# A change to a kernel

A Trainium2 kernel in Tile for eight cores. Each change is traced through the code before it is run; then its result is given, and at the end why.

## The inputs

From the reference program:

~~~python
D_MODEL = 1024
BATCH = 1
SEQ = 256
DEPTH = 2
N_MIXERS = 2
N_SSD_LAYERS = (DEPTH + 1) // 2
N_SC_LAYERS = DEPTH // 2
RMS_EPS = 1e-5
D_FF = 2816
SSD_EXPAND = 2
SSD_D_INNER = SSD_EXPAND * D_MODEL
SSD_HEAD_DIM = 64
SSD_N_HEADS = SSD_D_INNER // SSD_HEAD_DIM
SSD_N_GROUPS = 4
SSD_HEADS_PER_GROUP = SSD_N_HEADS // SSD_N_GROUPS
SSD_D_STATE = 128
SSD_CONV_W = 4
SSD_CHUNK = 128
SSD_CONV_DIM = SSD_D_INNER + 2 * SSD_N_GROUPS * SSD_D_STATE
SSD_IN_DIM = SSD_D_INNER + SSD_CONV_DIM + SSD_N_HEADS
SSD_DT_MIN = 1e-3
SSD_DT_MAX = 1e-1
SC_CONV_W = 3
kernel_name = "hybrid_ssd_shortconv_macaron"
_drawn_inputs = setup_float32
def setup_float32(seed: int = 0) -> dict:
    key = jax.random.key(0)
    ks = jax.random.split(key, 20)
    f32 = jnp.float32
    nrm = lambda k, shape, fan_in: jax.random.normal(k, shape, f32) * (fan_in ** -0.5)
    x = jax.random.normal(ks[0], (BATCH, SEQ, D_MODEL), f32)
    norm_w = 1.0 + 0.01 * jax.random.normal(ks[1], (DEPTH, 3, D_MODEL), f32)
    ffn_w_gate = nrm(ks[2], (DEPTH, 2, D_MODEL, D_FF), D_MODEL)
    ffn_w_up = nrm(ks[3], (DEPTH, 2, D_MODEL, D_FF), D_MODEL)
    ffn_w_down = nrm(ks[4], (DEPTH, 2, D_FF, D_MODEL), D_FF)
    ssd_w_in = nrm(ks[5], (N_SSD_LAYERS, D_MODEL, SSD_IN_DIM), D_MODEL)
    ssd_conv_w = nrm(ks[6], (N_SSD_LAYERS, SSD_CONV_W, SSD_CONV_DIM), SSD_CONV_W)
    ssd_conv_b = 0.01 * jax.random.normal(ks[7], (N_SSD_LAYERS, SSD_CONV_DIM), f32)
    dt0 = jnp.exp(jax.random.uniform(ks[8], (N_SSD_LAYERS, SSD_N_HEADS), f32)
                  * (math.log(SSD_DT_MAX) - math.log(SSD_DT_MIN)) + math.log(SSD_DT_MIN))
    ssd_dt_bias = dt0 + jnp.log(-jnp.expm1(-dt0))
    ssd_a_log = jnp.log(jax.random.uniform(ks[9], (N_SSD_LAYERS, SSD_N_HEADS), f32, 1.0, 16.0))
    ssd_d = 1.0 + 0.1 * jax.random.normal(ks[10], (N_SSD_LAYERS, SSD_N_HEADS), f32)
    ssd_norm_w = 1.0 + 0.01 * jax.random.normal(ks[11], (N_SSD_LAYERS, SSD_D_INNER), f32)
    ssd_w_out = nrm(ks[12], (N_SSD_LAYERS, SSD_D_INNER, D_MODEL), SSD_D_INNER)
    sc_w_in = nrm(ks[13], (N_SC_LAYERS, D_MODEL, 3 * D_MODEL), D_MODEL)
    sc_conv_w = nrm(ks[14], (N_SC_LAYERS, SC_CONV_W, D_MODEL), SC_CONV_W)
    sc_w_out = nrm(ks[15], (N_SC_LAYERS, D_MODEL, D_MODEL), D_MODEL)
    final_norm_w = 1.0 + 0.01 * jax.random.normal(ks[16], (D_MODEL,), f32)
    return {"x": x, "norm_w": norm_w, "ffn_w_gate": ffn_w_gate, "ffn_w_up": ffn_w_up,
            "ffn_w_down": ffn_w_down, "ssd_w_in": ssd_w_in, "ssd_conv_w": ssd_conv_w,
            "ssd_conv_b": ssd_conv_b, "ssd_dt_bias": ssd_dt_bias, "ssd_a_log": ssd_a_log,
            "ssd_d": ssd_d, "ssd_norm_w": ssd_norm_w, "ssd_w_out": ssd_w_out,
            "sc_w_in": sc_w_in, "sc_conv_w": sc_conv_w, "sc_w_out": sc_w_out,
            "final_norm_w": final_norm_w}
def setup_float32(seed=0):
    import zlib
    import numpy as np
    out = dict(_drawn_inputs(seed))
    spreads = {}
    factors = {'norm_w': 2.96,
     'ssd_conv_b': 4.222,
     'ssd_norm_w': 21.238,
     'final_norm_w': 32.724,
     'ssd_d': 8.0}
    for name, (base, spread) in spreads.items():
        noise = np.random.default_rng([zlib.crc32(name.encode()), seed]).standard_normal(out[name].shape)
        drawn = base * np.exp(spread * noise) if base else spread * noise
        out[name] = __import__('jax').numpy.asarray(drawn.astype(out[name].dtype))
    for name, factor in factors.items():
        out[name] = (out[name] * factor).astype(out[name].dtype)
    return out
def setup_inputs():
    return {k: jnp.asarray(v).astype(jnp.bfloat16) for k, v in setup_float32(0).items()}
~~~

## The kernel

This version passes the check below. Parts that the changes do not touch are left out, as marked.

~~~python
from concourse import mybir
import concourse.bass as bass
BF = mybir.dt.bfloat16
F32 = mybir.dt.float32
ALU = mybir.AluOpType
ACTF = mybir.ActivationFunctionType
ET = mybir.EngineType
D = 1024
FL = 352
EPS = 1e-5
SHARD = ("core_a", "core_b", "hbm")
def input_shard_spec():
    return {
# ... lines 14 to 17 left out
        "ssd_norm_w": (None, SHARD),
# ... lines 19 to 21 left out
        "sc_conv_w": (None, None, SHARD),
        "sc_w_out": (None, SHARD, None),
    }
def kernel(tc, ins, outs):
# ... lines 26 to 32 left out
    ):
        K = Kern(tc, nc, ins, outs, wp, cp, xp, sp, pp)
        K.build()
class Kern:
# ... lines 37 to 45 stand in the diff
        wp, cp = self.wp, self.cp
        self.wf = {}
        for i in range(4):
            self.wf[i] = (wp.tile([128, 8 * FL + 32], BF, name=f"wg{i}"), wp.tile([128, 8 * FL + 32], BF, name=f"wu{i}"),
                          wp.tile([128, 3, D], BF, name=f"wd{i}"))
        self.w_dt = wp.tile([128, 8, 4], BF, name="w_dt")
        self.w_xi = wp.tile([128, 8, 512], BF, name="w_xi")
# ... lines 53 to 57 left out
        self.stage2 = cp.tile([21, 128], BF, name="stage2")
# ... lines 59 to 61 left out
        self.xs = {(h, j): cp.tile([128, D], BF, name=f"xs{h}{j}") for h in range(2) for j in range(2)}
        self.xs_n = {0: 0, 1: 0}
    def ffn_pieces(self, i):
        ins, S = self.ins, self.nc.sync
        a, b = i // 2, i % 2
        g, u, d = self.wf[i]
        gs = ins["ffn_w_gate"][a, b].rearrange("(k p) f -> p k f", p=128)
        us = ins["ffn_w_up"][a, b].rearrange("(k p) f -> p k f", p=128)
        ds_ = ins["ffn_w_down"][a, b]
# ... lines 71 to 78 left out
    def loads_early(self):
        nc, ins, xp = self.nc, self.ins, self.xp
        V = nc.vector
        x = ins["x"]
        self.xin = {h: xp.tile([128, D], BF, name=f"x0_{h}") for h in range(2)}
        nc.sync.dma_start(out=self.xin[0][:], in_=x[0, 0:128, :])
        nc.scalar.dma_start(out=self.stage[:], in_=ins["norm_w"].rearrange("a b (k p) -> (a b k) p", p=128))
        f0 = self.ffn_pieces(0)
        for p in f0[0:2]:
            p()
        nc.sync.dma_start(out=self.xin[1][:], in_=x[0, 128:256, :])
# ... lines 90 to 96 stand in the diff
        V.memset(self.brow[:], 0.0)
        for h in range(2):
# ... lines 99 to 111 stand in the diff
        pid, S = self.pid_sp, nc.sync
        win = ins["ssd_w_in"][0].rearrange("(k p) f -> p k f", p=128)
        gsp = (pid // 2) * 128
        S.dma_start(out=self.w_dt[:], in_=win[:, :, bass.ds(pid * 4 + 5120, 4)])
        S.dma_start(out=self.w_xi[:, :, 256:384], in_=win[:, :, bass.ds(gsp + 4096, 128)])
        S.dma_start(out=self.w_xi[:, :, 384:512], in_=win[:, :, bass.ds(gsp + 4608, 128)])
        cb = ins["ssd_conv_b"]
        for j, n in enumerate(("ssd_dt_bias", "ssd_a_log", "ssd_d")):
            S.dma_start(out=self.h4[:, j, :], in_=ins[n][0:1, :].to_broadcast([128, 4]))
        S.dma_start(out=self.brow[0:1, 0:256], in_=cb[:, bass.ds(pid * 256, 256)])
        S.dma_start(out=self.brow[0:1, 256:384], in_=cb[:, bass.ds(gsp + 2048, 128)])
        S.dma_start(out=self.brow[0:1, 384:512], in_=cb[:, bass.ds(gsp + 2560, 128)])
        scw = ins["sc_w_in"][0].rearrange("(k p) f -> p k f", p=128)
        f1, f2, f3 = self.ffn_pieces(1), self.ffn_pieces(2), self.ffn_pieces(3)
        sc = [lambda j=j: S.dma_start(out=self.w_sc[:, :, j * 128:(j + 1) * 128],
                                      in_=scw[:, :, bass.ds(pid * 128 + j * 1024, 128)]) for j in range(3)]
        self.queue = {
            ("send", 0, 0): [lambda: S.dma_start(out=self.w_xi[:, :, 0:256], in_=win[:, :, bass.ds(pid * 256 + 2048, 256)])],
            ("gath", 0, 0): [lambda: S.dma_start(out=self.w_z[:], in_=win[:, :, bass.ds(pid * 256, 256)])],
            ("send", 0, 1): [lambda: S.dma_start(out=self.w_so[:], in_=ins["ssd_w_out"][0].rearrange("(m p) f -> p m f", p=128))],
# ... lines 132 to 139 left out
            ("gath", 2, 1): [lambda: S.dma_start(out=self.w_sco[:], in_=ins["sc_w_out"][0])],
            ("send", 3, 0): f3[0:2],
            ("gath", 3, 0): f3[2:3],
            ("send", 3, 1): f3[3:4] + f3[5:6],
# ... lines 144 to 149 stand in the diff
    def consts_early(self):
        nc, cp = self.nc, self.cp
        V, P = nc.vector, nc.gpsimd
        identf = cp.tile([128, 128], F32, name="identf")
        P.memset(identf[:], 0.0)
        P.affine_select(out=identf[:], in_=identf[:], compare_op=ALU.not_equal, fill=1.0,
# ... lines 156 to 162 left out
        self.ident = cp.tile([128, 128], BF, name="ident")
        self.ident32 = cp.tile([128, 128], F32, name="ident32")
        self.identf = identf
    def consts_ident(self):
        V = self.nc.vector
        V.tensor_copy(self.ident[:], self.identf[:])
        V.tensor_scalar(self.ident32[:], self.identf[:], 32.0, None, ALU.mult)
    def consts_mid(self):
        nc, cp = self.nc, self.cp
        V, P = nc.vector, nc.gpsimd
        self.sel1 = cp.tile([128, 128], BF, name="sel1")
        self.selh = cp.tile([128, 128], BF, name="selh")
        self.selr = cp.tile([128, 128], BF, name="selr")
        for t in (self.sel1, self.selh, self.selr):
            V.memset(t[:], 0.0)
        with nc.allow_low_precision("one-hot sum"):
            V.tensor_reduce(out=self.sel1[:, 0:16], in_=self.ident.rearrange("p (r t) -> p t r", t=16),
                            axis=mybir.AxisListType.X, op=ALU.add)
        V.tensor_scalar(self.selh[:, 0:16], self.sel1[:, 0:16], 0.5, None, ALU.mult)
        V.tensor_copy(self.selr[:, 0:16], self.ident[:, 0:16])
        self.triu = cp.tile([128, 128], F32, name="triu")
        P.memset(self.triu[:], 1.0)
        P.affine_select(out=self.triu[:], in_=self.triu[:], compare_op=ALU.is_ge, fill=0.0,
                        base=0, pattern=[[1, 128]], channel_multiplier=-1)
        self.mneg = cp.tile([128, 128], BF, name="mneg")
        P.memset(self.mneg[:], 0.0)
        P.affine_select(out=self.mneg[:], in_=self.mneg[:], compare_op=ALU.is_ge, fill=-1e30,
# ... lines 190 to 192 left out
        P.memset(self.xpad[:], 0.0)
        P.memset(self.xapad[:], 0.0)
    def consts_norm(self):
        nc, cp = self.nc, self.cp
        ps = self.pp.tile([128, 48], BF, name="msc", tag="R1")
        nc.tensor.transpose(ps[:], self.stage[:], self.ident[0:48, 0:48])
# ... lines 199 to 201 left out
    def consts_cols(self):
        nc, cp = self.nc, self.cp
        V = nc.vector
        ps = self.pp.tile([128, 22], BF, name="msc2", tag="R1")
        nc.tensor.transpose(ps[:, 0:21], self.stage2[:], self.ident[0:21, 0:21])
        self.cols2 = cp.tile([128, 24], F32, name="cols2")
        V.tensor_copy(self.cols2[:, 0:21], ps[:, 0:21])
# ... lines 209 to 220 stand in the diff
        self.h4f = cp.tile([128, 3, 4], F32, name="h4f")
        V.tensor_copy(self.h4f[:], self.h4[:])
        self.dh = cp.tile([128, 4], F32, name="dh")
# ... lines 224 to 228 left out
        self.na = cp.tile([128, 4], F32, name="na")
        A.activation(self.na[:], self.h4f[:, 1, :], ACTF.Exp)
# ... lines 231 to 233 left out
        for e in range(2):
            V.tensor_tensor(out=pb[:, :, e, :], in0=idv[:, :, 0, :], in1=idv[:, :, 1, :], op=ALU.add)
        self.triub = cp.tile([128, 128], BF, name="triub")
        V.tensor_copy(self.triub[:], self.triu[:])
    def consts_late(self):
        for k in range(3):
            self.nc.vector.tensor_scalar(self.cds[:, k, :], self.ident[:], self.cols2[:, 16 + k:17 + k], None, ALU.mult)
    def scale_wso(self, m, eng):
        w, c = self.w_so[:, m, :], self.cols2[:, 19 + m:20 + m]
        if eng == "A":
            self.nc.scalar.activation(w, w, ACTF.Copy, scale=c)
        else:
            self.nc.vector.tensor_scalar(w, w, c, None, ALU.mult)
    def warm(self, n, tag):
        T = self.nc.tensor
        ps = self.pp.tile([128, 128], F32, name="warm", tag=tag)
        for _ in range(n):
            T.matmul(ps[:], self.ones_b[:], self.ones_b[:], start=True, stop=True)
    def T(self, h, i):
        self.T_sq(h, i)
        self.T_pe(h, i)
        self.T_ev(h, i)
    def T_sq(self, h, i):
        if i > 0:
            self.cc.wait_inc(*self.pend_x.pop(h), acquire=[self.xin[h][:]])
        self.sq_act(h)
        self.sq_inv(h)
    def sq_act(self, h):
        nc, sp = self.nc, self.sp
# ... lines 263 to 265 left out
    def sq_inv(self, h):
        nc, sp = self.nc, self.sp
        iv = sp.tile([128, 1], F32, name="inv", tag=f"inv{h}")
        st = sp.tile([128, 1], F32, name="sst", tag=f"sst{h}")
# ... lines 270 to 272 left out
    def T_pe(self, h, i):
        nc, sp, pp = self.nc, self.sp, self.pp
        xin = self.xin[h]
        pz = pp.tile([128, 2, 128], BF, name="xTz_ps", tag="R0")
        p0 = pp.tile([128, 4, 128], BF, name="xT0_ps", tag="xt0")
        p1 = pp.tile([128, 2, 128], BF, name="xT1_ps", tag="xt1")
        for k in range(8):
            out = pz[:, k, :] if k < 2 else p0[:, k - 2, :] if k < 6 else p1[:, k - 6, :]
            nc.tensor.transpose(out, xin[:, k * 128:(k + 1) * 128], self.ident[:])
        self.tp[h] = (pz, p0, p1)
    def T_ev(self, h, i):
        nc, sp, pp = self.nc, self.sp, self.pp
        xin = self.xin[h]
        pz, p0, p1 = self.tp[h]
        xT = sp.tile([128, 8, 128], BF, name="xT", tag=f"xT{h}")
        for k in (0, 2, 4):
            src = pz[:] if k == 0 else p0[:, k - 2:k, :]
            nc.vector.tensor_tensor(out=xT[:, k:k + 2, :], in0=src,
                                    in1=self.nw[:, i, k:k + 2].unsqueeze(2).to_broadcast([128, 2, 128]), op=ALU.mult)
        for k in (6, 7):
            nc.scalar.activation(xT[:, k, :], p1[:, k - 6, :], ACTF.Copy, scale=self.nw[:, i, k:k + 1])
        self.xT[h] = xT
    def IB(self, h):
        self.IB_dg(h)
        self.IB_mm(h)
    def IB_dg(self, h):
        self.dg = self.sp.tile([128, 128], F32, name="dg", tag="dg")
        self.nc.vector.tensor_scalar(self.dg[:], self.ident32[:], self.inv[h][:], None, ALU.mult)
    def IB_mm(self, h):
        nc, sp, pp = self.nc, self.sp, self.pp
        ib = pp.tile([128, 128], F32, name="ib", tag="xt1")
        nc.tensor.matmul(ib[:], self.ones32[:], self.dg[:], start=True, stop=True)
        ibs = sp.tile([128, 128], F32, name="ibs", tag=f"ibs{h}")
        nc.scalar.copy(ibs[:], ib[:])
        self.ib[h] = ibs
    KO = tuple(range(8))
    def proj(self, out, w, c0, xT):
        for j, k in enumerate(self.KO):
            self.nc.tensor.matmul(out, w[:, k, c0:c0 + 128], xT[:, k, :], start=j == 0, stop=j == 7)
    def fproj(self, out, w, c0, xT):
        for j, k in enumerate(self.KO):
            self.nc.tensor.matmul(out, w[:, k * FL + c0:k * FL + c0 + 128], xT[:, k, :], start=j == 0, stop=j == 7)
# ... lines 315 to 325 stand in the diff
        gs = sp.tile([128, 3, 128], F32, name="gs", tag="gs")
        nc.vector.tensor_tensor(out=gs[:], in0=self.gp[:], in1=self.ib[h].unsqueeze(1).to_broadcast([128, 3, 128]), op=ALU.mult)
        sg = sp.tile([128, 3, 128], F32, name="sg", tag="sg")
        nc.scalar.activation(sg[:], gs[:], ACTF.Silu)
        self.sg[h] = sg
    def upp(self, h, f):
        nc, sp, pp = self.nc, self.sp, self.pp
        u = self.wf[f][1]
        u01 = pp.tile([128, 2, 128], F32, name="u01", tag="Y")
        u2 = pp.tile([128, 128], F32, name="u2", tag="D1")
        for m in range(2):
            self.fproj(u01[:, m, :], u, m * 128, self.xT[h])
        self.fproj(u2[:], u, 256, self.xT[h])
# ... lines 339 to 345 stand in the diff
    def down(self, h, f, step):
        aT, wd = self.aT[h], self.wf[f][2]
        self.out_mm([(aT[:, 0, :], wd[:, 0, :]), (aT[:, 1, :], wd[:, 1, :]), (aT[0:96, 2, :], wd[0:96, 2, :])])
    def outproj(self, h, step, pairs, extra=None):
        self.out_mm(pairs)
        self.out_ev(h, step, extra)
    def out_mm(self, pairs):
        nc, pp = self.nc, self.pp
        n = len(pairs)
        self.dp = [pp.tile([128, 512], F32, name=f"dp{j}", tag=f"D{j}") for j in range(2)]
        for j in range(2):
            for q, (a, wt) in enumerate(pairs):
                nc.tensor.matmul(self.dp[j][:], a, wt[:, j * 512:(j + 1) * 512], start=q == 0, stop=q == n - 1)
    def out_ev(self, h, step, extra=None):
# ... lines 360 to 367 stand in the diff
            nc.vector.tensor_tensor(out=pay[:, D + 1:D + 2], in0=ex, in1=pay[:, D:D + 1], op=ALU.subtract)
        rv = self.rbuf[step, h]
        s = self.sems.pop()
        inc = self.cc.remote_dma_broadcast_einops(rv[:], pay, remote_sem=s, rearrange="R (S t) f -> S (R t) f")
        self.pend_r[h] = (s, inc)
        self.release(("send", step, h), last)
    def gnorm(self, h):
        nc, sp, pp = self.nc, self.sp, self.pp
        rv = self.rbuf[1, h]
        self.cc.wait_inc(*self.pend_r.pop(h), acquire=[rv[:]])
        pr = pp.tile([128, 1], F32, name="pr", tag="xt1")
        for e in range(2):
            nc.tensor.matmul(pr[:], self.pairm[:], rv[:, D + e:D + e + 1], start=e == 0, stop=e == 1)
        st = sp.tile([128, 1], F32, name="gst", tag="gst")
        nc.vector.tensor_scalar(st[:], pr[:], float(512 * EPS), 1.0 / 512, ALU.add, ALU.mult)
        iv = sp.tile([128, 1], F32, name="giv", tag="giv")
        nc.gpsimd.tensor_tensor(out=iv[:], in0=st[:], in1=self.mhalf[:], op=ALU.pow)
        self.giv = iv
    def gsel(self):
        nc, sp, iv = self.nc, self.sp, self.giv
        self.sels = sp.tile([128, 128], BF, name="sels", tag="sels")
        nc.vector.tensor_scalar(self.sels[:], self.sel1[:], iv[:], None, ALU.mult)
# ... lines 390 to 416 stand in the diff
        self.pend_x[h] = (s, inc)
        self.xin[h] = xb
# ... lines 419 to 426 stand in the diff
            for m in range(2):
# ... lines 428 to 454 stand in the diff
        V.scalar_tensor_tensor(out=dt[:], in0=self.dvv[:], scalar=0.0, in1=l1[:], op0=ALU.max, op1=ALU.add)
        ac = sp.tile([128, 4], F32, name="ac", tag="ac")
        V.scalar_tensor_tensor(out=ac[:], in0=dt[:], scalar=-1.0, in1=self.na[:], op0=ALU.mult, op1=ALU.mult)
        ah = sp.tile([128, 2, 4], BF, name="ah", tag=f"ah{h}")
        V.tensor_copy(ah[:, 0, :], ac[:])
        V.tensor_tensor(out=self.up[:, 2:4, lo:lo + 128], in0=self.xb[:], in1=ibb, op=ALU.mult)
        V.tensor_tensor(out=ah[:, 1, :], in0=ac[:], in1=ah[:, 0, :], op=ALU.subtract)
        hd = sp.tile([128, 4], F32, name="hd", tag=f"hd{h}")
        V.tensor_scalar(hd[:], dt[:], 0.5, None, ALU.mult)
        V.tensor_tensor(out=self.up[:, 0:2, lo:lo + 128], in0=xx[:], in1=ibb, op=ALU.mult)
        self.hd[h], self.ah[h] = hd, ah
    def ssd2a(self, h):
        nc, sp, pp = self.nc, self.sp, self.pp
        V, A, T = nc.vector, nc.scalar, nc.tensor
        ah = self.ah[h]
        cs = pp.tile([128, 4], F32, name="cs", tag="xt1")
        for e in range(2):
            T.matmul(cs[:], self.triub[:], ah[:, e, :], start=e == 0, stop=e == 1)
        ab = pp.tile([128, 4, 128], F32, name="ab", tag="R1" if h else "D0")
        for q in range(4):
            for e in range(2):
                T.matmul(ab[:, q, :], ah[:, e, q:q + 1].to_broadcast([128, 128]), self.triub[:],
# ... lines 477 to 479 left out
        if h == 1:
            self.E = sp.tile([128, 4, 128], BF, name="E", tag="E")
            A.activation(self.E[:], ab[:], ACTF.Exp)
        else:
            self.de = sp.tile([128, 4], F32, name="de", tag="de")
            V.tensor_tensor(out=self.de[:], in0=ab[:, :, 127], in1=self.nacs[:], op=ALU.add)
        self.abp = ab
    def ssd2b(self, h):
        nc, sp, pp = self.nc, self.sp, self.pp
        V, A, T = nc.vector, nc.scalar, nc.tensor
        o = h * 128
        ab, nacs = self.abp, self.nacs
        bc = pp.tile([128, 2, 128], F32, name="bcp", tag="X")
# ... lines 493 to 497 left out
        xc = pp.tile([128, 256], F32, name="xc", tag="Y")
        for c in range(2):
            for k in range(4):
                T.matmul(xc[:, c * 128:(c + 1) * 128], self.up[:, c, o + k:o + k + 128], self.cdx[:, k, c, :],
                         start=(c == 0 and k == 0), stop=False, skip_group_check=True)
        T.matmul(xc[:], self.ones_b[:], self.brow[:, 0:256], start=False, stop=True, skip_group_check=True)
        L = sp.tile([128, 4, 128], BF, name="L", tag="L")
        bt = sp.tile([128, 2, 128], F32, name="bt", tag="bt")
        xt = sp.tile([128, 256], F32, name="xt", tag="xt")
        A.activation(bt[:], bc[:], ACTF.Tanh, scale=0.5)
        for q in range(2):
            A.activation(L[:, q, :], ab[:, q, :], ACTF.Exp, bias=nacs[:, q:q + 1])
        if h == 0:
            self.B2 = self.cp.tile([128, 2, 2, 128], BF, name="B2")
        V.scalar_tensor_tensor(out=self.B2[:, h], in0=bt[:], scalar=1.0, in1=bc[:], op0=ALU.add, op1=ALU.mult)
        A.activation(xt[:], xc[:], ACTF.Tanh, scale=0.5)
        for q in range(2, 4):
            A.activation(L[:, q, :], ab[:, q, :], ACTF.Exp, bias=nacs[:, q:q + 1])
        if h == 0:
            self.dec = sp.tile([128, 4], F32, name="dec", tag="dec")
            A.activation(self.dec[:], self.de[:], ACTF.Exp)
        x2 = sp.tile([128, 4, 64], F32, name="x2", tag="x2")
        V.scalar_tensor_tensor(out=x2.rearrange("p a b -> p (a b)"), in0=xt[:], scalar=1.0, in1=xc[:], op0=ALU.add, op1=ALU.mult)
        self.Lm, self.x2 = L, x2
    def ssd3(self, h):
        nc, sp, pp = self.nc, self.sp, self.pp
        V, A, T = nc.vector, nc.scalar, nc.tensor
        xT, ib, L, x2, hd = self.xT[h], self.ib[h], self.Lm, self.x2, self.hd[h]
        nb = 1 + h
        cbp = pp.tile([128, nb, 128], F32, name="cbp", tag="X")
        zp = pp.tile([128, 2, 128], F32, name="zp", tag="R0")
        self.proj(zp[:, 0, :], self.w_z, 0, xT)
        for b in range(nb):
            T.matmul(cbp[:, b, :], self.B2[:, b, 0, :], self.B2[:, h, 1, :], start=True, stop=True)
        self.proj(zp[:, 1, :], self.w_z, 128, xT)
        cb = sp.tile([128, nb, 128], BF, name="cb", tag=f"cb{h}")
        A.activation(cb[:], cbp[:], ACTF.Copy, scale=0.25)
# ... lines 535 to 556 stand in the diff
        xD, M = self.xD, self.M
        yp = pp.tile([128, 2, 128], F32, name="yp", tag="Y")
        for p in range(2):
            T.matmul(yp[:, p, :], xD[:, 2 * p:2 * p + 2, :].rearrange("p a b -> p (a b)"), self.ident[:], start=True, stop=False)
            for e in range(2):
                if h == 1:
                    T.matmul(yp[:, p, :], self.xapad[:, p, e, :], self.Mo[:, 2 * p + e, :], start=False, stop=False)
                T.matmul(yp[:, p, :], self.xpad[:, h, p, e, :], M[:, 2 * p + e, :], start=False, stop=e == 1)
        z2 = sp.tile([128, 2, 128], F32, name="z2", tag="z2")
        V.scalar_tensor_tensor(out=z2[:], in0=self.zt[:], scalar=1.0, in1=self.zs[:], op0=ALU.add, op1=ALU.mult)
        gT = sp.tile([128, 2, 128], BF, name="gT", tag=f"gT{h}")
        V.scalar_tensor_tensor(out=gT[:], in0=yp[:], scalar=0.5, in1=z2[:], op0=ALU.mult, op1=ALU.mult)
        gq = sp.tile([128, 2, 128], BF, name="gq", tag=f"gq{h}")
        V.tensor_tensor(out=gq[:], in0=gT[:], in1=gT[:], op=ALU.mult)
        self.gT[h], self.gq[h] = gT, gq
    def xap(self):
        for e in range(2):
            self.nc.vector.tensor_tensor(out=self.xapad[:, :, e, e * 64:e * 64 + 64], in0=self.xpad[:, 0, :, e, e * 64:e * 64 + 64],
                                         in1=self.dec[:, e::2].unsqueeze(2).to_broadcast([128, 2, 64]), op=ALU.mult)
    def ssd5(self, h):
# ... lines 577 to 583 stand in the diff
        self.outproj(h, 1, [(gT[:, p, :], self.w_so[:, p, :]) for p in range(2)], extra=rowsq)
    def SC_a(self, h):
# ... lines 586 to 597 stand in the diff
        V.tensor_tensor(out=t1[:], in0=self.sc12[:], in1=ib.unsqueeze(1).to_broadcast([128, 2, 128]), op=ALU.mult)
        V.tensor_tensor(out=self.cup[:, 2 + h * 128:2 + h * 128 + 128], in0=t1[:, 0, :], in1=t1[:, 1, :], op=ALU.mult)
        self.bg = sp.tile([128, 128], F32, name="sct0", tag="sct0")
        V.tensor_tensor(out=self.bg[:], in0=self.sc0[:], in1=ib[:], op=ALU.mult)
    def SC_b(self, h, o, i):
        nc, sp, pp = self.nc, self.sp, self.pp
        c0 = h * 128
        vp = pp.tile([128, 128], F32, name="vp", tag="X")
        for k in range(3):
            nc.tensor.matmul(vp[:], self.cds[:, k, :], self.cup[:, c0 + k:c0 + k + 128], start=k == 0, stop=k == 2)
# ... lines 608 to 614 stand in the diff
        xin = self.xin[h]
        C = 576
        self.cc.wait_inc(*self.pend_x.pop(h), acquire=[xin[:]])
        s1 = sp.tile([128, 1], F32, name="ss1", tag=f"ss1{h}")
        s2 = sp.tile([128, 1], F32, name="ss2", tag=f"ss2{h}")
        j1 = sp.tile([128, D], BF, name="j1", tag="j1")
        nc.scalar.activation(j1[:, 0:C], xin[:, 0:C], ACTF.Square, accum_out=s1[:])
        V.scalar_tensor_tensor(out=j1[:, C:], in0=xin[:, C:], scalar=1.0, in1=xin[:, C:],
                               op0=ALU.mult, op1=ALU.mult, accum_out=s2[:])
        xl = sp.tile([128, 8, 128], BF, name="xl", tag="xT0").rearrange("p a b -> p (a b)").bitcast(F32)
        xr = sp.tile([128, 8, 128], BF, name="xr", tag="xT1").rearrange("p a b -> p (a b)").bitcast(F32)
        P.tensor_tensor(out=xr[:, 0:384], in0=xin[:, 640:1024], in1=self.fw[:, 640:1024], op=ALU.mult)
        st = sp.tile([128, 1], F32, name="sst", tag=f"sst{h}")
        V.tensor_scalar(st[:], s1[:], s2[:], float(D * EPS), ALU.add, ALU.add)
        iv = sp.tile([128, 1], F32, name="inv", tag=f"inv{h}")
        P.tensor_tensor(out=iv[:], in0=st[:], in1=self.mhalf[:], op=ALU.pow)
        V.tensor_tensor(out=xl, in0=xin[:, 0:512], in1=self.fw[:, 0:512], op=ALU.mult)
        V.tensor_tensor(out=xr[:, 384:512], in0=xin[:, 512:640], in1=self.fw[:, 512:640], op=ALU.mult)
        y = sp.tile([128, D + 2], BF, name="yo", tag=f"pay{h}")[:, 0:D]
        V.tensor_scalar(y[:, 0:512], xl, iv[:], None, ALU.mult)
        nc.scalar.activation(y[:, 640:1024], xr[:, 0:384], ACTF.Copy, scale=iv[:])
# ... lines 636 to 647 stand in the diff
        for st in range(6):
            for h in range(2):
                w = D + (2 if st == 1 else 0)
                self.rbuf[st, h] = xp.tile([128, w], BF, name=f"rb{st}{h}")
                self.gbuf[st, h] = xp.tile([128, D], BF, name=f"gb{st}{h}")
                shared += [self.rbuf[st, h][:], self.gbuf[st, h][:]]
# ... lines 654 to 659 left out
    def program(self):
        nc = self.nc
        A = nc.scalar
        self.consts_early()
        self.loads_early()
        A.preload_act_table_set("silu_and_others")
# ... lines 666 to 762 stand in the diff
~~~

## The check

Each version is built for the chip and then run in the instruction-level simulator with its race detector on. The run must end, and the outputs must be finite and agree with the reference within bounds. A version can fail by a data race, a semaphore race, a deadlock, NaN or inf, wrong values, a read of memory that it has not written, or a refusal by the build. The simulator fills memory that was never written with NaN and refuses most reads of bytes that still belong to an earlier tile. Tile gives a tile its slot at its first write; tiles of one tag take their slots in the order in which the code first writes them, while other ready work may be reordered; a deadlock over slots is found when the kernel is built. The race detector takes semaphore waits and drains, with what follows from them, as order. Queue order serves between TensorE's matmuls and transposes, except in the row-tile case below; on another engine it does not order a compute instruction's write after an earlier compute instruction's read, whatever the distance. It also counts as data races, when nothing orders them, two engines on one PSUM bank and 32-partition quadrant, reads included; two matmuls from different row tiles of one tiling mode into one bank and quadrant; and two Pool instructions in which different Q7 cores both read or both write the same 16 partitions, the cores being counted from each operand's start partition. A wait on an engine's compute instruction covers its earlier compute instructions. Most reads of SBUF or PSUM bytes last written under another tensor's name are refused, padding included.

## Change 1, to the kernel above

~~~diff
--- before.py
+++ after.py
@@ -37,9 +37,9 @@
     def __init__(self, tc, nc, ins, outs, wp, cp, xp, sp, pp):
         self.tc, self.nc, self.ins, self.outs = tc, nc, ins, outs
         self.wp, self.cp, self.xp, self.sp, self.pp = wp, cp, xp, sp, pp
-    def after(self, inst, anchor):
-        if anchor is not None:
-            self.tc.add_manual_dep(inst.ins, anchor.ins.name,
+    def after(self, inst, anchors):
+        for a in anchors:
+            self.tc.add_manual_dep(inst.ins, a.ins.name,
                                    mybir.DependencyInfo(mybir.DependencyClass.Sync, mybir.DependencyReason.SCHED_ONLY),
                                    reason="keep the DMA queues free for the exchanges")
     def alloc(self):
@@ -90,7 +90,7 @@
         for p in f0[2:]:
             p()
         self.pid_sp = nc.sync.partition_id()
-        pid_pl = nc.gpsimd.partition_id()
+        self.pid_pl = pid_pl = nc.gpsimd.partition_id()
         for h in range(2):
             V.memset(self.xs[h, 0][:], 0.0)
         self.consts_ident()
@@ -99,13 +99,6 @@
             V.memset(self.xs[h, 1][:], 0.0)
         for h in range(2):
             nc.gpsimd.dma_start(out=self.xs[h, 0][0:16, :], in_=x[0, bass.ds(pid_pl * 16 + h * 128, 16), :])
-        gpl = (pid_pl // 2) * 128
-        cw, st, P = ins["ssd_conv_w"][0], self.stage2, nc.gpsimd
-        P.dma_start(out=st[0:8, :], in_=cw[:, bass.ds(pid_pl * 256, 256)].rearrange("k (c p) -> k c p", p=128))
-        P.dma_start(out=st[8:12, :], in_=cw[:, bass.ds(gpl + 2048, 128)])
-        P.dma_start(out=st[12:16, :], in_=cw[:, bass.ds(gpl + 2560, 128)])
-        P.dma_start(out=st[16:19, :], in_=ins["sc_conv_w"][0])
-        P.dma_start(out=st[19:21, :], in_=ins["ssd_norm_w"].rearrange("a (m p) -> (a m) p", p=128))
         for g, u, _ in self.wf.values():
             V.memset(g[:, 8 * FL:], 0.0)
             V.memset(u[:, 8 * FL:], 0.0)
@@ -144,6 +137,14 @@
             ("gath", 3, 1): f3[4:5],
             ("send", 4, 0): [lambda: S.dma_start(out=self.fw[:], in_=ins["final_norm_w"][:].unsqueeze(0).to_broadcast([128, D]))],
         }
+    def loads_rows(self):
+        gpl = (self.pid_pl // 2) * 128
+        cw, st, P = self.ins["ssd_conv_w"][0], self.stage2, self.nc.gpsimd
+        P.dma_start(out=st[0:8, :], in_=cw[:, bass.ds(self.pid_pl * 256, 256)].rearrange("k (c p) -> k c p", p=128))
+        P.dma_start(out=st[8:12, :], in_=cw[:, bass.ds(gpl + 2048, 128)])
+        P.dma_start(out=st[12:16, :], in_=cw[:, bass.ds(gpl + 2560, 128)])
+        P.dma_start(out=st[16:19, :], in_=self.ins["sc_conv_w"][0])
+        P.dma_start(out=st[19:21, :], in_=self.ins["ssd_norm_w"].rearrange("a (m p) -> (a m) p", p=128))
     def release(self, key, anchor):
         for p in self.queue.pop(key, []):
             self.after(p(), anchor)
@@ -209,12 +210,15 @@
         self.cdx = cp.tile([128, 4, 2, 128], BF, name="cdx")
         self.cdb = cp.tile([128, 4, 2, 128], BF, name="cdb")
         self.cds = cp.tile([128, 3, 128], BF, name="cds")
-    def consts_diag(self):
+    def consts_diag(self, part):
         V, A = self.nc.vector, self.nc.scalar
-        for k in range(4):
+        for k in range(2 * part, 2 * part + 2):
             for c in range(2):
-                V.tensor_scalar(self.cdb[:, k, c, :], self.ident[:], self.cols2[:, 8 + 4 * c + k:9 + 4 * c + k], None, ALU.mult)
                 A.activation(self.cdx[:, k, c, :], self.ident[:], ACTF.Copy, scale=self.cols2[:, k * 2 + c:k * 2 + c + 1])
+        if part == 0:
+            for k in range(4):
+                for c in range(2):
+                    V.tensor_scalar(self.cdb[:, k, c, :], self.ident[:], self.cols2[:, 8 + 4 * c + k:9 + 4 * c + k], None, ALU.mult)
     def consts_ssd(self):
         nc, cp = self.nc, self.cp
         V, A = nc.vector, nc.scalar
@@ -315,11 +319,13 @@
     def gate(self, h, f):
         gp = self.pp.tile([128, 3, 128], F32, name="gp", tag="X")
         g = self.wf[f][0]
+        self.IB_dg(h)
         for k in range(8):
+            if k == 6:
+                self.IB_mm(h)
             for m in range(3):
                 self.nc.tensor.matmul(gp[:, m, :], g[:, k * FL + m * 128:k * FL + m * 128 + 128], self.xT[h][:, k, :],
                                       start=k == 0 and m == 0, stop=k == 7, skip_group_check=True)
-        self.IB(h)
         self.gp = gp
     def silu(self, h):
         nc, sp = self.nc, self.sp
@@ -339,7 +345,8 @@
         si = sp.tile([128, 3, 128], F32, name="si", tag="si")
         aT = sp.tile([128, 3, 128], BF, name="aT", tag=f"aT{h}")
         V = nc.vector
-        V.tensor_tensor(out=si[:], in0=self.sg[h][:], in1=self.ib[h].unsqueeze(1).to_broadcast([128, 3, 128]), op=ALU.mult)
+        V.tensor_tensor(out=si[:, 0:2, :], in0=self.sg[h][:, 0:2, :], in1=self.ib[h].unsqueeze(1).to_broadcast([128, 2, 128]), op=ALU.mult)
+        V.tensor_tensor(out=si[:, 2, :], in0=self.sg[h][:, 2, :], in1=self.ib[h][:], op=ALU.mult)
         V.tensor_tensor(out=aT[:, 0:2, :], in0=u01[:], in1=si[:, 0:2, :], op=ALU.mult)
         V.tensor_tensor(out=aT[:, 2, :], in0=u2[:], in1=si[:, 2, :], op=ALU.mult)
         self.aT[h] = aT
@@ -360,8 +367,8 @@
         nc, sp = self.nc, self.sp
         w = D + (2 if extra is not None else 0)
         pay = sp.tile([128, D + 2], BF, name="pay", tag=f"pay{h}")[:, 0:w]
-        nc.vector.tensor_copy(pay[:, 0:512], self.dp[0][:])
-        last = nc.scalar.copy(pay[:, 512:1024], self.dp[1][:])
+        last = [nc.vector.tensor_copy(pay[:, 0:512], self.dp[0][:]),
+                nc.scalar.copy(pay[:, 512:1024], self.dp[1][:])]
         if extra is not None:
             ex = extra()
             nc.vector.tensor_copy(pay[:, D:D + 1], ex)
@@ -390,27 +397,39 @@
     def red(self, h, step):
         self.red_mm(h, step)
         self.red_ev(h, step)
-    def red_mm(self, h, step):
+    def red_pre(self, h, full=False):
+        nc, pp = self.nc, self.pp
+        xo = self.xs[h, self.xs_n[h]]
+        rp1 = pp.tile([128, 512], F32, name="rp1", tag="R1")
+        nc.tensor.matmul(rp1[:], self.selr[:], xo[:, 512:1024], start=True, stop=False)
+        self.pre[h] = rp1
+    def red_mm(self, h, step, act=False):
         nc, pp = self.nc, self.pp
         rv = self.rbuf[step, h]
-        xo = self.xs[h, self.xs_n[h]]
         sel = self.sel1 if step == 4 else self.selh
-        rp = [pp.tile([128, 512], F32, name=f"rp{q}", tag=f"R{q}") for q in range(2)]
-        nc.tensor.matmul(rp[1][:], self.selr[:], xo[:, 512:1024], start=True, stop=False)
+        if h not in self.pre:
+            self.red_pre(h)
+        rp0 = pp.tile([128, 512], F32, name="rp0", tag="R0")
+        rp1 = self.pre.pop(h)
+        if act:
+            nc.tensor.matmul(rp0[:], self.selr[:], self.xs[h, self.xs_n[h]][:, 0:512], start=True, stop=False)
         if step == 1:
             sel = self.sels
         else:
             self.cc.wait_inc(*self.pend_r.pop(h), acquire=[rv[:]])
-        for q in range(2):
-            nc.tensor.matmul(rp[q][:], sel[:], rv[:, q * 512:(q + 1) * 512], start=q == 0, stop=True)
-        self.rp = rp
-    def red_ev(self, h, step):
+        nc.tensor.matmul(rp0[:], sel[:], rv[:, 0:512], start=not act, stop=True)
+        nc.tensor.matmul(rp1[:], sel[:], rv[:, 512:1024], start=False, stop=True)
+        self.rp = (rp0, rp1)
+    def red_ev(self, h, step, act=False):
         nc, rp = self.nc, self.rp
         j = self.xs_n[h]
         xo, xn = self.xs[h, j], self.xs[h, 1 - j]
         self.xs_n[h] = 1 - j
-        nc.vector.tensor_tensor(out=xn[0:16, 0:512], in0=rp[0][0:16, :], in1=xo[0:16, 0:512], op=ALU.add)
-        last = nc.scalar.copy(xn[0:16, 512:1024], rp[1][0:16, :])
+        if act:
+            a = nc.scalar.copy(xn[0:16, 0:512], rp[0][0:16, :])
+        else:
+            a = nc.vector.tensor_tensor(out=xn[0:16, 0:512], in0=rp[0][0:16, :], in1=xo[0:16, 0:512], op=ALU.add)
+        last = [a, nc.scalar.copy(xn[0:16, 512:1024], rp[1][0:16, :])]
         xb = self.gbuf[step, h]
         s = self.sems.pop()
         inc = self.cc.remote_dma_broadcast_einops(xb[:], xn[0:16, :], remote_sem=s, repeat="R t f -> S (R t) f")
@@ -419,8 +438,9 @@
         self.release(("gath", step, h), last)
     def ssd1a(self, h):
         nc, sp, pp = self.nc, self.sp, self.pp
-        V, T = nc.vector, nc.tensor
+        V, A, T = nc.vector, nc.scalar, nc.tensor
         xT = self.xT[h]
+        xx = pp.tile([128, 2, 128], F32, name="xx", tag="Y")
         dp = pp.tile([128, 4], F32, name="dtp", tag="D1")
         self.xb = pp.tile([128, 2, 128], F32, name="xb", tag="X")
         for k in range(8):
@@ -428,27 +448,27 @@
                 T.matmul(self.xb[:, m, :], self.w_xi[:, k, 256 + m * 128:384 + m * 128], xT[:, k, :],
                          start=k == 0 and m == 0, stop=k == 7, skip_group_check=True)
             T.matmul(dp[:], xT[:, k, :], self.w_dt[:, k, :], start=k == 0, stop=k == 7)
+        for m in range(2):
+            self.proj(xx[:, m, :], self.w_xi, m * 128, xT)
+        self.IB_dg(h)
         i32 = sp.tile([128, 1], F32, name="i32", tag="i32")
         V.tensor_scalar(i32[:], self.inv[h][:], 32.0, None, ALU.mult)
         dv = sp.tile([128, 4], F32, name="dv", tag="dv")
         V.scalar_tensor_tensor(out=dv[:], in0=dp[:], scalar=i32[:], in1=self.h4f[:, 0, :], op0=ALU.mult, op1=ALU.add)
-        self.na_ = sp.tile([128, 4], F32, name="nab", tag="nab")
-        V.scalar_tensor_tensor(out=self.na_[:], in0=dv[:], scalar=-1.0, in1=dv[:], op0=ALU.mult, op1=ALU.min)
-        self.dvv = dv
-        self.IB_dg(h)
-    def ssd1b(self, h):
-        nc, sp, pp = self.nc, self.sp, self.pp
-        V, A, T = nc.vector, nc.scalar, nc.tensor
+        na = sp.tile([128, 4], F32, name="nab", tag="nab")
+        V.scalar_tensor_tensor(out=na[:], in0=dv[:], scalar=-1.0, in1=dv[:], op0=ALU.mult, op1=ALU.min)
         e1 = sp.tile([128, 4], F32, name="e1", tag="e1")
-        A.activation(e1[:], self.na_[:], ACTF.Exp)
+        A.activation(e1[:], na[:], ACTF.Exp)
         l1 = sp.tile([128, 4], F32, name="l1", tag="l1")
         A.activation(l1[:], e1[:], ACTF.Ln, bias=1.0)
+        self.dvv, self.l1, self.xx = dv, l1, xx
+    def ssd1b(self, h):
+        nc, sp, pp = self.nc, self.sp, self.pp
+        V, A, T = nc.vector, nc.scalar, nc.tensor
+        l1, xx = self.l1, self.xx
         self.IB_mm(h)
         A.preload_act_table_set("exp_and_others")
         ib = self.ib[h]
-        xx = pp.tile([128, 2, 128], F32, name="xx", tag="Y")
-        for m in range(2):
-            self.proj(xx[:, m, :], self.w_xi, m * 128, self.xT[h])
         lo = 3 + h * 128
         ibb = ib.unsqueeze(1).to_broadcast([128, 2, 128])
         dt = sp.tile([128, 4], F32, name="dt", tag="dt")
@@ -535,22 +555,22 @@
         for e in range(2):
             V.tensor_tensor(out=self.xpad[:, h, :, e, e * 64:e * 64 + 64], in0=x2[:, e::2, :],
                             in1=hd[:, e::2].unsqueeze(2).to_broadcast([128, 2, 64]), op=ALU.mult)
+        M = sp.tile([128, 4, 128], BF, name="M", tag="M")
+        V.tensor_tensor(out=M[:], in0=L[:], in1=cb[:, h, :].unsqueeze(1).to_broadcast([128, 4, 128]), op=ALU.mult)
         xD = sp.tile([128, 4, 64], BF, name="xD", tag="xD")
         V.tensor_tensor(out=xD[:], in0=x2[:], in1=self.dh.unsqueeze(2).to_broadcast([128, 4, 64]), op=ALU.mult)
-        self.zp, self.cb, self.xD = zp, cb, xD
+        self.zp, self.cb, self.xD, self.M = zp, cb, xD, M
     def ssd3b(self, h):
         sp, V, A = self.sp, self.nc.vector, self.nc.scalar
-        zp, cb, xD, L, ib = self.zp, self.cb, self.xD, self.Lm, self.ib[h]
+        zp, cb, ib = self.zp, self.cb, self.ib[h]
         zs = sp.tile([128, 2, 128], F32, name="zs", tag="zs")
         V.tensor_tensor(out=zs[:], in0=zp[:], in1=ib.unsqueeze(1).to_broadcast([128, 2, 128]), op=ALU.mult)
         zt = sp.tile([128, 2, 128], F32, name="zt", tag="zt")
         A.activation(zt[:], zs[:], ACTF.Tanh, scale=0.5)
-        M = sp.tile([128, 4, 128], BF, name="M", tag="M")
-        V.tensor_tensor(out=M[:], in0=L[:], in1=cb[:, h, :].unsqueeze(1).to_broadcast([128, 4, 128]), op=ALU.mult)
         if h == 1:
             self.Mo = sp.tile([128, 4, 128], BF, name="Mo", tag="Mo")
             V.tensor_tensor(out=self.Mo[:], in0=self.E[:], in1=cb[:, 0, :].unsqueeze(1).to_broadcast([128, 4, 128]), op=ALU.mult)
-        self.M, self.zs, self.zt = M, zs, zt
+        self.zs, self.zt = zs, zt
     def ssd4(self, h):
         nc, sp, pp = self.nc, self.sp, self.pp
         V, A, T = nc.vector, nc.scalar, nc.tensor
@@ -577,7 +597,7 @@
         T = self.nc.tensor
         gT, gq = self.gT[h], self.gq[h]
         def rowsq():
-            sq = self.pp.tile([128, 1], F32, name="sq", tag="xt1")
+            sq = self.pp.tile([128, 1], F32, name="sq", tag="Y")
             for p in range(2):
                 T.matmul(sq[:], gq[:, p, :], self.ones_b[:, 0:1], start=p == 0, stop=p == 1)
             return sq[:]
@@ -586,12 +606,14 @@
         pp = self.pp
         self.sc12 = pp.tile([128, 2, 128], F32, name="sc12", tag="X")
         self.sc0 = pp.tile([128, 128], F32, name="sc0", tag="Y")
+        self.IB_dg(h)
         for k in range(8):
+            if k == 6:
+                self.IB_mm(h)
             for m in (1, 2, 0):
                 out = self.sc0[:] if m == 0 else self.sc12[:, m - 1, :]
                 self.nc.tensor.matmul(out, self.w_sc[:, k, m * 128:m * 128 + 128], self.xT[h][:, k, :],
                                       start=k == 0 and m != 2, stop=k == 7, skip_group_check=True)
-        self.IB(h)
     def SC_ev(self, h):
         sp, V, ib = self.sp, self.nc.vector, self.ib[h]
         t1 = sp.tile([128, 2, 128], F32, name="sct1", tag="sct1")
@@ -608,7 +630,7 @@
         bv = sp.tile([128, 128], BF, name="bv", tag="bv")
         nc.vector.tensor_tensor(out=bv[:], in0=vp[:], in1=self.bg[:], op=ALU.mult)
         self.out_mm([(bv[:], self.w_sco[:])])
-        self.then_T(h, 4, o, i)
+        self.then_T(h, 4, o, i, late=i == 4)
     def final(self, h):
         nc, sp = self.nc, self.sp
         V, P = nc.vector, nc.gpsimd
@@ -636,12 +658,13 @@
         V.tensor_scalar(y[:, 512:640], xr[:, 384:512], iv[:], None, ALU.mult)
         rows = slice(h * 128, (h + 1) * 128)
         nc.sync.dma_start(out=self.outs[0][0, rows, 0:512], in_=y[:, 0:512])
-        nc.scalar.dma_start(out=self.outs[0][0, rows, 512:1024], in_=y[:, 512:1024])
+        (nc.scalar if h else nc.sync).dma_start(out=self.outs[0][0, rows, 512:1024], in_=y[:, 512:1024])
     def build(self):
         tc, nc, xp = self.tc, self.nc, self.xp
         self.rbuf, self.gbuf = {}, {}
         self.xT, self.inv, self.ib, self.sg, self.aT = {}, {}, {}, {}, {}
         self.pend_r, self.pend_x = {}, {}
+        self.pre = {}
         self.tp, self.ab, self.L, self.dv = {}, {}, {}, {}
         self.hd, self.ah, self.gT, self.gq = {}, {}, {}, {}
         shared = []
@@ -666,97 +689,106 @@
         self.warm(22, "X")
         self.consts_norm()
         self.T(0, 0)
-        self.warm(16, "X")
+        self.loads_rows()
+        self.warm(10, "X")
         self.consts_mid()
         self.gate(0, 0)
         self.T(1, 0)
         self.silu(0)
         self.upp(0, 0)
-        self.gate(1, 0)
-        self.silu(1)
         self.down(0, 0, 0)
         self.out_ev(0, 0)
         self.consts_cols()
-        self.consts_diag()
-        self.upp(1, 0)
-        self.red(0, 0)
+        self.consts_diag(0)
+        self.ffn(1, 0, 0)
         A.preload_act_table_set("natural_log_exp_and_others")
-        self.down(1, 0, 0)
-        self.out_ev(1, 0)
         self.consts_ssd()
-        self.warm(8, "X")
-        self.T(0, 1)
         self.ssd1a(0)
         self.ssd1b(0)
         self.red_mm(1, 0)
+        self.red_ev(1, 0)
+        self.scale_wso(0, "A")
         self.ssd2a(0)
-        self.red_ev(1, 0)
         self.ssd2b(0)
-        self.scale_wso(0, "V")
-        self.scale_wso(1, "V")
         self.ssd3(0)
-        self.ssd3b(0)
         self.cc.wait_inc(*self.pend_x.pop(1), acquire=[self.xin[1][:]])
-        self.T_pe(1, 1)
-        self.ssd4(0)
-        self.T_ev(1, 1)
         self.sq_act(1)
         self.sq_inv(1)
+        self.ssd3b(0)
+        self.T_pe(1, 1)
+        self.T_ev(1, 1)
+        self.scale_wso(1, "A")
         A.preload_act_table_set("natural_log_exp_and_others")
+        self.ssd4(0)
         self.ssd1a(1)
         self.ssd5(0)
         self.ssd1b(1)
         self.ssd2a(1)
         self.xap()
+        self.gnorm(0)
         self.ssd2b(1)
-        self.gnorm(0)
+        self.gsel()
+        self.red_mm(0, 1)
+        self.red_ev(0, 1)
         self.ssd3(1)
+        A.preload_act_table_set("silu_and_others")
+        self.ssd3b(1)
+        self.ssd4(1)
+        self.T_sq(0, 2)
+        self.T_pe(0, 2)
+        self.T_ev(0, 2)
+        self.ssd5(1)
+        self.gate(0, 1)
+        self.silu(0)
+        self.gnorm(1)
+        self.upp(0, 1)
         self.gsel()
-        self.ssd3b(1)
-        A.preload_act_table_set("silu_and_others")
-        self.red(0, 1)
-        self.ssd4(1)
-        self.ssd5(1)
-        self.T(0, 2)
-        self.ffn(0, 1, 2)
+        self.red_mm(1, 1)
+        self.red_ev(1, 1)
+        self.down(0, 1, 2)
+        self.then_T(0, 2, 1, 2)
         self.ffn(1, 1, 2)
         self.consts_late()
         self.ffn(0, 2, 3)
         self.ffn(1, 2, 3)
         self.SC_a(0)
-        self.red_mm(1, 3)
+        self.red_mm(1, 3, act=True)
         self.SC_ev(0)
-        self.red_ev(1, 3)
+        self.red_ev(1, 3, act=True)
         self.SC_b(0, 1, 4)
         self.SC_a(1)
-        self.red_mm(0, 4)
+        self.red_mm(0, 4, act=True)
         self.SC_ev(1)
-        self.red_ev(0, 4)
+        self.red_ev(0, 4, act=True)
         self.SC_b(1, 0, 5)
         self.ffn(0, 3, 5)
         nc.vector.tensor_scalar(self.fw[:], self.fw[:], 32.0, None, ALU.mult)
         self.ffn(1, 3, 5)
+        self.final(0)
         self.red(1, 5)
-        self.final(0)
         self.final(1)
     def ffn(self, h, f, st):
         o = 1 - h
         prev = st - 1 if h == 0 else st
-        if prev == 1:
-            self.gnorm(o)
         self.gate(h, f)
-        if prev == 1:
-            self.gsel()
         self.red_mm(o, prev)
         self.silu(h)
         self.red_ev(o, prev)
+        if st == 0:
+            self.consts_diag(1)
         self.upp(h, f)
         self.down(h, f, st)
         self.then_T(h, st, o, prev + 1)
-    def then_T(self, h, st, o, i):
+    def then_T(self, h, st, o, i, late=False):
         if i < 6:
-            self.T_sq(o, i)
-        self.out_ev(h, st)
-        if i < 6:
+            if late:
+                self.out_ev(h, st)
+                self.T_sq(o, i)
+            else:
+                self.T_sq(o, i)
+                self.out_ev(h, st)
             self.T_pe(o, i)
+            self.red_pre(h)
             self.T_ev(o, i)
+        else:
+            self.out_ev(h, st)
~~~

### Trace

1. Hunks in order.
 - `after` loops over a list of anchors.
 - `pid_pl` is kept as `self.pid_pl`. The five `stage2` DMAs move into `loads_rows`.
 - `consts_diag(part)` splits the `cdx` writes.
 - `gate` and `SC_a` call `IB_dg` first and `IB_mm` (tag xt1) at k == 6.
 - `upp` splits the `si` multiply.
 - `out_ev` and `red_ev` pass `last` as a list.
 - `red_pre` opens `rp1` (R1) early. `red_mm` and `red_ev` gain `act`.
 - `ssd1a` now writes `xx` (Y) and computes `e1` and `l1`; `ssd1b` reads `xx` and `l1`.
 - `M` moves from `ssd3b` to `ssd3`.
 - `sq` moves from xt1 to Y.
 - `then_T` gains `late` and `red_pre`.
 - One output DMA changes queue.
 - `self.pre` is added, and the program is reordered.

2. Anchors. Both printed callers of `release` pass a list: `last = [nc.vector.tensor_copy(...), nc.scalar.copy(...)]` and `last = [a, nc.scalar.copy(...)]`. Iterating the list is therefore legal. Each anchor is issued before its DMA in code, so no edge points backwards.

3. `stage2`. The row ranges 0:8, 8:12, 12:16, 16:19 and 19:21 fill all 21 rows. `loads_rows()` runs after `T(0, 0)`, and the only printed reader is the transpose in `consts_cols`, which comes after `out_ev(0, 0)`. The tile is written before it is read, under its own name. `self.pid_pl` is set in `loads_early`, before use.

4. `cdx`. Part 0 covers k = 0, 1 and all of `cdb`. Part 1 covers k = 2, 3 and sits under `if st == 0` in `ffn`. The only call with st 0 is `ffn(1, 0, 0)`, so part 1 runs once, before `ssd2b(0)` reads `self.cdx[:, k, c, :]`. No diagonal stays unwritten.

5. `IB_mm` inside `gate`: can xt1 block the gate? The previous xt1 tile is `p1`, read by the two activations in `T_ev`. These also write xT k = 6, 7, which the gate needs next, and they wait on nothing in the gate. `dg` needs `self.inv[h]`, from an earlier `sq_inv`. `gp` lies in X, so the `start=True` of `ib` clears another bank's bits; the Trainium skill's PSUM page limits that clearing to the bank written. `SC_a` has the same shape, with X and Y.

6. `upp`. `si[:, 2, :]`, `sg[:, 2, :]` and `self.ib[h][:]` are all [128,128] in SBUF starting at partition 0. The pieces cover 0:2 and 2. The operands are legal.

7. `red_pre`: does another R1 tile come between its opening and `red_mm`?
 - First trip: `then_T(1,0,0,1)` opens `rp1` for h = 1. `consts_ssd`, `ssd1a(0)` and `ssd1b(0)` follow, with printed tags Y, D1, X and xt1, then `red_mm(1, 0)` pops it. Some lines of `consts_ssd` are left out.
 - `ab` of `ssd2a(1)` takes R1 only after `red_ev(1, 0)` has read `rp1`. `red_mm(0, 1)` finds no entry and opens its own `rp1` after `ssd2b(1)`, the last printed reader of `ab`.
 - Middle: `then_T(0,2,1,2)` opens h = 0, and `ffn(1,1,2)` pops it as (0,2). From there every `then_T(h, ...)` is followed by a `red_mm` of the same h.
 - Last: `then_T(0,5,1,5)` opens h = 0, popped as (0,5). `then_T(1,5,0,6)` skips the opening since i is 6, and `red(1, 5)` opens its own.
 `xs_n[h]` changes only in `red_ev(h)`, so the early read takes the same `xo`. The accumulation survives the gap because no other tile can hold that bank.

8. R0 order: `pz`, `rp0`, `pz` and so on through the ffn chain. In the SSD part the order is `rp0`(1,0), `zp`(0), `pz`(1,1), `rp0`(0,1), `zp`(1), `pz`(0,2). `zp(0)` is read in `ssd3b(0)`, placed before `T_pe(1, 1)`; `zp(1)` is read in `ssd3b(1)`, before `T_pe(0, 2)`. No reader follows the next writer.

9. `act=True`. `rp0` starts with `selr` on `xo[:, 0:512]`, then adds `sel` on `rv` with `start=not act`, which is False. The sum equals the former PSUM value plus `xo`. With `act=False` the first matmul has start True and VectorE adds `xo`. Both give rows 0:16 the same residual sum.

10. Tag Y, the sharpest place. In code order come `yp`(0), `xx`(1) from `ssd1a(1)`, `sq`(0) from `ssd5(0)`, and `xc`(1). `xx`(1) is read only in `ssd1b(1)`, written after `ssd5(0)`. So `sq`(0) must wait for work later in the code. Is that a cycle? The reader is the product into `self.up[:, 0:2, lo:lo + 128]`, needing `xx` and `ib`. `ib` needs `dg`, issued in `ssd1a(1)`, and xt1, whose last tile `p1` is read in `T_ev(1, 1)`. `ibs1` was last read by `upp(1, 0)`. Nothing in that chain reads `sq`, the `pay` tail, or D0 and D1. Since other ready work may be reordered, `IB_mm(1)` and the product can run ahead of `sq`. `out_ev(0, 1)` is delayed, not blocked. `gnorm(0)` waits on that payload, but it comes later than `ssd1b(1)`.

11. Other tags around it.
 - X: `cbp`(0) is read by `cb` before `xb`(1).
 - D1: `dtp`(1) is read in `ssd1a(1)` before `out_mm` of `ssd5(0)`.
 - D0: `ab`(0) is finished in `ssd2b(0)`.
 - xt1: `cs`(1) precedes `pr`(0).
 - Y at the end: `yp`(1), `sq`(1), `u01`.
 - M and xD of chunk 0 are read in `ssd4(0)`, before `ssd3(1)` writes them again.
 No tag closes a cycle.

12. `M` in `ssd3` uses `L`, bound there from `self.Lm`, and `cb[:, h, :]`, with `nb` = 1 + h. `Mo` still comes from `self.cb`. `self.na_` has lost its only printed reader, so no name dangles.

13. Semaphores and waits. `pend_r`: (1,0) is popped in `red_mm(1,0)`, (0,1) in `gnorm(0)` and (1,1) in `gnorm(1)`, so `red_mm` with step 1 skips the pop. `pend_x`: h = 1 is popped by the explicit wait, h = 0 by `T_sq(0, 2)`. `final(0)` pops step 5 of h = 0, sent in `ffn(1,3,5)`, so moving `red(1, 5)` later is safe. `sems.pop()` still runs 12 + 12 times, alike on every core. `sels` for h = 0 is used before the second `gsel`, and `giv` likewise.

14. Weight releases. `w_so` is released at ("send",0,1), in `out_ev(1, 0)`, before either `scale_wso`; `w_z` at `red_ev(0, 0)`, before `ssd3(0)`. `upp(0, 1)` now precedes `red_ev(1, 1)`, formerly it followed. If a `wf[1]` up piece hung on ("gath",1,1), it would be read unwritten. Those queue entries are left out, so nothing printed shows that fault.

15. Weighing. No printed line gives a race, a cycle or an unwritten read. The riskiest access is `sq` in Y behind `xx`(1), closed by `ssd1b(1)` depending on nothing from `ssd5(0)`. The remaining risk is the hidden release entry for `wf[1]`, and after it a build refusal over slot order. The forecast is a pass.

Verdict before the run: it passes the check (chance of passing: 75 in 100).

### Result

The version deadlocked.

~~~text
concourse.bass_interp.DeadlockException: Deadlock detected!
Tile sq_841 (needed by I-842, InstMatmult from kernel.py::602) is waiting for a slot of tag 'Y' of pool 'ps' (bufs=1); all of that tag's slots are held by xx_777.
If the tiles on a line above must be live at the same time, raise bufs= for their tag or give some of them another tag.
Core 0, ins I-843, InstMatmult from kernel.py::602 deadlocked waiting for instruction I-842, InstMatmult from kernel.py::602 to start in instruction I-843
Core 0, ins I-844, InstTensorCopy from kernel.py::374 deadlocked waiting for instruction I-843, InstMatmult from kernel.py::602 to complete in instruction I-844
Core 0, ins I-845, InstTensorTensor from kernel.py::375 deadlocked waiting for instruction I-844, InstTensorCopy from kernel.py::374 to complete in instruction I-845
Core 0, ins I-846, InstRemoteDMABroadcastHostgenTriggerAnt from kernel.py::378 deadlocked waiting for instruction I-844, InstTensorCopy from kernel.py::374 to complete in instruction I-846
Core 0, ins I-846, InstRemoteDMABroadcastHostgenTriggerAnt from kernel.py::378 deadlocked waiting for instruction I-845, InstTensorTensor from kernel.py::375 to complete in instruction I-846
Core 0, ins I-850, InstMatmult from kernel.py::308 deadlocked waiting for instruction I-843, InstMatmult from kernel.py::602 to start in instruction I-850
Core 0, ins I-852, InstTensorCopy from kernel.py::310 deadlocked waiting for instruction I-850, InstMatmult from kernel.py::308 to complete in instruction I-852
Core 0, ins I-853, InstLoadActFuncSet from kernel.py::470 deadlocked waiting for instruction I-852, InstTensorCopy from kernel.py::310 to start in instruction I-853
Core 0, ins I-855, InstTensorScalarPtr from kernel.py::475 deadlocked waiting for instruction I-845, InstTensorTensor from kernel.py::375 to start in instruction I-855
Core 0, ins I-857, InstTensorScalarPtr from kernels/tile_own_e
~~~

## Trying a fix

The message says that `sq_841` waits for the only slot of tag Y, held by `xx_777`. `ssd1a(1)` writes `xx`; its only reader is the product into `self.up` in `ssd1b(1)`, which needs `ib`. Between them `ssd5(0)` writes `sq`. The matmul of `IB_mm(1)`, I-850, waits for I-843 of `sq` to start, and I-843 waits for I-842. So `sq` waits for `xx`, `xx` for `ib`, and `ib` for `sq`: the reordering that step 10 assumed does not happen. Line 602's move to Y, with `xx` now in `ssd1a`, set it off. The message is cut after I-855. For chunk 0 `sq` needs a bank whose readers all precede it. In xt1 the last tile is `p1`, read in `T_ev(1, 1)`. For chunk 1 Y is free after `gT`, so it stays, and the new order stays too.

~~~diff
--- before.py
+++ after.py
@@ -598,5 +598,5 @@
         gT, gq = self.gT[h], self.gq[h]
         def rowsq():
-            sq = self.pp.tile([128, 1], F32, name="sq", tag="Y")
+            sq = self.pp.tile([128, 1], F32, name="sq", tag="Y" if h else "xt1")
             for p in range(2):
                 T.matmul(sq[:], gq[:, p, :], self.ones_b[:, 0:1], start=p == 0, stop=p == 1)
~~~

`sq`(0) now waits only for `p1`, and `ib`(1) waits only for the two VectorE reads of `sq` in `out_ev(0, 1)`, which need nothing from `ssd1b(1)`. No bank is added. In code order the printed readers of each remaining PSUM tile precede the next tile of its tag. The remaining risk is a left-out release entry, above all the pieces of `wf[1]`, or a race that the deadlock hid. A pass is likely. Chance of passing: 86 in 100.

The patched version passed the check.

The run confirms that the wait is gone, for the check alone, the patched version not having been run on a chip. The patch cures it and keeps Y for chunk 1. "Line 602's move to Y" names the matmul; the tag stands on line 600. "waits only for `p1`" and "waits only for the two VectorE reads" hold for the slot: the matmuls also read `gq` and `self.dg`. The `wf[1]` risk was a guess at left-out lines.

## Why change 1 failed

The deciding rule, from the message with the code: with one slot, a tile's first write waits for the earlier tile's last reader, so the two deadlock where that reader, or something it needs, is ordered on its engine behind that write or behind an instruction that needs it. Before the change `sq` used xt1, and `xx` was first written in `ssd1b`, after `ssd5(0)`.

On a chip. The build stops while the instructions are being ordered, so no program exists and nothing reaches a chip.

The trace in hindsight. Step 10 found the right place and the right pair, then closed it with "Since other ready work may be reordered, `IB_mm(1)` and the product can run ahead of `sq`". That took for granted a reordering that `tc.manual_schedule()` in `build` rules out. It followed operands and slots ("Nothing in that chain reads `sq`") and left out the engines' queues. Yet the printed order puts the `sq` matmuls before the `IB_mm(1)` matmul on TensorE, and the `pay` copy and subtraction that need `sq` before the product on VectorE. Listing those in code order would have shown the ring.

Step 10's "`out_ev(0, 1)` is delayed, not blocked", step 11's "No tag closes a cycle", and step 15's "No printed line gives a race, a cycle" and its closing line for `sq` inherit the error. Step 14's open point, `upp(0, 1)` now standing before `red_ev(1, 1)`, stands the same in the patched version, which met no unwritten read. The slot orders listed for R1, R0 and X in steps 7, 8 and 11 recount correctly.

To carry over. When a change moves a tile's first write earlier or a reader later, or gives another tile its tag, list every writer and reader of a one-slot tag in code order. Where a manual schedule fixes the engines' order, a later tile's write standing before the earlier tile's last reader should not be excused by possible reordering: check each engine's order too.
